# A change to a kernel

A Trainium2 kernel in Tile. Each change is traced through the code before it is run; then its result is given, and at the end why.

## The inputs

From the reference program:

~~~python
D_MODEL = 1024
BATCH = 1
SEQ = 512
DEPTH = 2
GRID_W = 64
ROPE_THETA = 10000.0
Q_BLOCK = 128
EPS = 1e-6
N_MIXERS = 2
N_MEM = 256
MEM_HEADS = 4
MEM_HEAD_DIM = 128
MEM_W = MEM_HEADS * MEM_HEAD_DIM
MLA_HEADS = 8
MLA_Q_RANK = 384
MLA_KV_RANK = 256
MLA_NOPE = 128
MLA_ROPE = 64
MLA_V = 128
MLA_IN_W = MLA_Q_RANK + MLA_KV_RANK + MLA_ROPE
GQA_HEADS = 8
GQA_KV_HEADS = 2
GQA_HEAD_DIM = 128
GQA_Q_W = GQA_HEADS * GQA_HEAD_DIM
GQA_KV_W = GQA_KV_HEADS * GQA_HEAD_DIM
GQA_IN_W = GQA_Q_W + 2 * GQA_KV_W
MIX_W = MLA_HEADS * MLA_V + MEM_W
D_FF = -(-8 * D_MODEL // (3 * 256)) * 256
kernel_name = "hybrid_mla_gqa_memory_encoder"
_drawn_inputs = setup_inputs
def setup_inputs(seed: int = 0) -> dict:
    key = jax.random.key(seed)
    ks = iter(jax.random.split(key, 32))
    n_mla = (DEPTH + 1) // 2
    n_gqa = DEPTH // 2
    def w(shape, fan_in):
        return jax.random.normal(next(ks), shape, jnp.float32) * (fan_in ** -0.5)
    def gain(shape):
        return 1.0 + 0.05 * jax.random.normal(next(ks), shape, jnp.float32)
    return {
        "x": jax.random.normal(next(ks), (BATCH, SEQ, D_MODEL), jnp.float32),
        "mem": jax.random.normal(next(ks), (BATCH, N_MEM, D_MODEL), jnp.float32),
        "mem_norm": gain((D_MODEL,)),
        "norm_mix": gain((DEPTH, D_MODEL)),
        "norm_ffn": gain((DEPTH, D_MODEL)),
        "w_out": w((DEPTH, MIX_W, D_MODEL), MIX_W),
        "w_mem_kv": w((DEPTH, D_MODEL, 2 * MEM_W), D_MODEL),
        "memq_norm": gain((DEPTH, MEM_HEAD_DIM)),
        "memk_norm": gain((DEPTH, MEM_HEAD_DIM)),
        "w_gate_up": w((DEPTH, D_MODEL, 2 * D_FF), D_MODEL),
        "w_down": w((DEPTH, D_FF, D_MODEL), D_FF),
        "mla_w_in": w((n_mla, D_MODEL, MLA_IN_W + MEM_W), D_MODEL),
        "mla_q_a_norm": gain((n_mla, MLA_Q_RANK)),
        "mla_w_q_b": w((n_mla, MLA_Q_RANK, MLA_HEADS * (MLA_NOPE + MLA_ROPE)), MLA_Q_RANK),
        "mla_kv_a_norm": gain((n_mla, MLA_KV_RANK)),
        "mla_w_kv_b": w((n_mla, MLA_KV_RANK, MLA_HEADS * (MLA_NOPE + MLA_V)), MLA_KV_RANK),
        "mla_q_norm": gain((n_mla, MLA_NOPE + MLA_ROPE)),
        "mla_k_norm": gain((n_mla, MLA_NOPE + MLA_ROPE)),
        "gqa_w_in": w((n_gqa, D_MODEL, GQA_IN_W + MEM_W), D_MODEL),
        "gqa_q_norm": gain((n_gqa, GQA_HEAD_DIM)),
        "gqa_k_norm": gain((n_gqa, GQA_HEAD_DIM)),
    }
def setup_inputs(seed=0):
    import zlib
    import numpy as np
    out = dict(_drawn_inputs(seed))
    spreads = {}
    factors = {'mem_norm': 8.0,
     'norm_mix': 5.588,
     'memq_norm': 8.0,
     'memk_norm': 8.0,
     'mla_q_a_norm': 8.0,
     'mla_kv_a_norm': 8.0,
     'mla_q_norm': 8.0,
     'mla_k_norm': 8.0,
     'gqa_q_norm': 8.0,
     'gqa_k_norm': 8.0}
    for name, (base, spread) in spreads.items():
        noise = np.random.default_rng([zlib.crc32(name.encode()), seed]).standard_normal(out[name].shape)
        drawn = base * np.exp(spread * noise) if base else spread * noise
        out[name] = __import__('jax').numpy.asarray(drawn.astype(out[name].dtype))
    for name, factor in factors.items():
        out[name] = (out[name] * factor).astype(out[name].dtype)
    return out
~~~

## The kernel

This version passes the check below. Parts that the changes do not touch are left out, as marked.

~~~python
import math
from contextlib import ExitStack
import numpy as np
import concourse.bass as bass
import concourse.tile as tile
from concourse import mybir
from concourse.masks import make_identity
from concourse._compat import with_exitstack
F32 = mybir.dt.float32
F32R = mybir.dt.float32r
I32 = mybir.dt.int32
AF = mybir.ActivationFunctionType
ALU = mybir.AluOpType
AX = mybir.AxisListType
P = 128
S = 512
D = 1024
NK = D // P
NM = 256
DFF = 2816
NF = DFF // P
EPS = 1e-6
GRID_W = 64
THETA = 10000.0
CFG = dict(mgap=3, mdel=7, warm=9, npre=(3, 3), pre=(6, 5), WC=512, mm=3, sc=3, tp=2, norm='V', G=33, T=9,
           W=7, WH=6, WF=3, RF=3, PR=4, delay=12, ssq='AV', ahead=1, gtag=('sc', 'mm', 'mm', 'mm'), LA=3, wlos='V',
           wloa='PPV', wlof='V', wlod='VP', scl='VVP', rm='VP', rad='P', hi='A', rawe='A', LW=2, tadd='V',
           r=(0.534, 0.925, 0.95, 5, 1.124, 0.86, 1.362))
G_MEM = 0
G_MIX = 8
G_FFN = 24
G_MEMQ = 40
G_MEMK = 42
G_QN = 44
G_KN = 45
G_QA = 46
G_KVA = 49
G_COLS = 51
@with_exitstack
def encoder_kernel(ctx: ExitStack, tc: tile.TileContext, a: dict, out: bass.AP):
    nc = tc.nc
    V, A, PE, GP = nc.vector, nc.scalar, nc.tensor, nc.gpsimd
    cp = ctx.enter_context(tc.tile_pool(name="cp", bufs=1))
    gp_ = ctx.enter_context(tc.tile_pool(name="gp", bufs=CFG["G"]))
    wpool = []
    def weight_pool(wide):
        if wpool:
            wpool[0][0].__exit__(None, None, None)
        guard = tc.tile_pool(name=nm("wp"), bufs=CFG["WF" if wide else "WH"], reuse_waits="tile")
        wpool[:] = [(guard, guard.__enter__(), 1024 if wide else CFG["WC"])]
    def wtile(dt, tag, bufs=None):
        return wpool[0][1].tile([P, wpool[0][2]], dt, tag=tag, name=nm(tag), **({"bufs": bufs} if bufs else {}))
    tp_ = ctx.enter_context(tc.tile_pool(name="tp", bufs=CFG["T"]))
    sp = ctx.enter_context(tc.tile_pool(name="sp", bufs=4))
    ps = ctx.enter_context(tc.tile_pool(name="ps", bufs=3, space=bass.MemoryType.PSUM))
    uid = [0]
    def nm(s):
        uid[0] += 1
        return f"{s}_{uid[0]}"
    def g4(shape=(P, 1024), dt=F32R, name="g"):
        return gp_.tile(list(shape), dt, tag="G", name=nm(name))
    def pair(dt=F32R, n=512, name="g"):
        t = g4((P, 2, 512), dt, name)
        return t[:, 0, :n], t[:, 1, :n]
    halves = {}
    def gt(shape=(P, 512), dt=F32R, kind=""):
        h = halves.pop((dt, kind), None)
        if h is None:
            h, halves[dt, kind] = pair(dt)
        if len(shape) == 2:
            return h[:, : shape[1]]
        if len(shape) == 3:
            return h.rearrange("p (a b) -> p a b", a=shape[1])
        return h.rearrange("p (a b c) -> p a b c", a=shape[1], b=shape[2])
    def tt(shape=(P, 512), dt=F32):
        return tp_.tile(list(shape), dt, tag="T", name=nm("t"))
    def pr():
        return tp_.tile([P, 512], F32, tag="pr", name=nm("pr"), bufs=CFG["PR"])
    def bank(tag):
        return ps.tile([P, 512], F32, tag=tag, name=nm(tag), bufs=CFG[tag])
    def small(n, tag, dt=F32, bufs=4):
        return sp.tile([P, 1 if n == 1 else 16], dt, tag=tag, name=nm(tag), bufs=bufs)[:, :n]
    def f(ap):
        return ap.bitcast(F32)
    weight_pool(False)
    idle = tt()
    V.memset(idle, 0.0)
    idle = idle.bitcast(mybir.dt.bfloat16)[:, :512]
    junk = cp.tile([P, P], F32, tag="junk", name="junk")
    A.activation(junk[:, :1], idle[:, :1], AF.Square)
    ib = bank("tp")
    for _ in range(CFG["warm"]):
        PE.matmul(ib, idle[:, :P], idle, start=True, stop=True)
    ident = cp.tile([P, P], F32, tag="ident", name="ident")
    make_identity(nc, ident)
    ones = cp.tile([P, 1], F32, tag="ones", name="ones")
    GP.memset(ones, 1.0)
    gains = cp.tile([P, G_COLS], F32, tag="gains", name="gains")
    nc.sync.dma_start(gains, a["gains"])
    junkv = cp.tile([P, P], F32, tag="junkv", name="junkv")
    def gcol(i):
        return gains[:, i : i + 1]
    def mm3(out, lh, rh, start, stop, skip=False):
        (lhi, llo), (rhi, rlo) = lh, rh
        PE.matmul(out, lhi, rhi, start=start, stop=False, skip_group_check=skip)
        PE.matmul(out, lhi, rlo, start=False, stop=False, skip_group_check=skip)
        PE.matmul(out, llo, rhi, start=False, stop=stop, skip_group_check=skip)
    cnt = {}
    def eng(kind):
        c = cnt.get(kind, 0)
        cnt[kind] = c + 1
        p = CFG[kind]
        return p[c % len(p)]
    phase = ["s"]
    def wsplit(raw, n, kind):
        hi, lo = wtile(F32R, "whi"), wtile(F32R, "wlo")
        A.copy(hi[:, :n], raw)
        (V if eng(kind) == "V" else GP).tensor_sub(lo[:, :n], raw, f(hi[:, :n]))
        return hi, lo
    nraw = [0]
    def load_raw(src, n):
        if wpool[0][2] == 1024:
            nraw[0] += 1
            raw = wtile(F32, "raw", CFG["RF"]) if nraw[0] % 2 and CFG["RF"] else g4(dt=F32, name="raw")
        else:
            raw = wtile(F32, "raw", CFG["W"])
        nc.sync.dma_start(raw[:, :n], src)
        return raw
    def load_w(src, n):
        return wsplit(load_raw(src, n)[:, :n], n, "wlo" + phase[0])
    def w_units(src, unit):
        n = src.shape[1] // unit
        per = max(1, wpool[0][2] // unit)
        nch = -(-n // per)
        u = 0
        for c in range(nch):
            m = (n - u + nch - c - 1) // (nch - c)
            w = load_w(src[:, u * unit : (u + m) * unit], m * unit)
            for j in range(m):
                yield wcols(w, j * unit, (j + 1) * unit)
            u += m
    def wcols(w, a0, a1):
        return w[0][:, a0:a1], w[1][:, a0:a1]
    def rsqrt(v, n):
# ... lines 145 to 151 left out
        for _ in range(2):
# ... lines 153 to 157 left out
        return y
    def token_rstd(ssq, n, d, tag):
        v = small(n, "rv")
        V.tensor_scalar(v, ssq, 1.0 / d, EPS, ALU.mult, ALU.add)
        y = rsqrt(v, n)
        r = small(2 * n, tag, bufs=1)
        V.tensor_copy(r[:, :n], y)
        V.tensor_mul(r[:, n:], y, y)
        return r[:, :n], r[:, n:]
    def head_scale(ssq, nt, nh, d, r, r2, tag="hs", bufs=3):
        n = nt * nh
        v = small(n, "rv")
# ... lines 170 to 183 left out
    def head_ssq(dst, src, nh, d):
        for h in range(nh):
            x = src[:, h * d : (h + 1) * d]
            if eng("ssq") == "A":
                A.activation(junk[:, :d], x, AF.Square, accum_out=dst[:, h : h + 1])
            else:
                V.scalar_tensor_tensor(junkv[:, :d], x, 1.0, x, ALU.mult, ALU.mult, accum_out=dst[:, h : h + 1])
    def split_gain(dst, src, g):
        if eng("hi") == "A":
            A.mul(dst[0], src, g)
        else:
            V.tensor_scalar_mul(dst[0], src, g)
        V.scalar_tensor_tensor(dst[1], src, g, f(dst[0]), ALU.mult, ALU.subtract)
    def split(dst, src):
        A.copy(dst[0], src)
        V.tensor_sub(dst[1], src, f(dst[0]))
    def acc_sq(acc, src, first):
        if first:
            A.activation(acc, src, AF.Square)
        else:
            s = tt()
            A.activation(s[:, : acc.shape[1]], src, AF.Square)
            V.tensor_add(acc, acc, s[:, : acc.shape[1]])
    def col_sums(dst, acc, nt):
        for t in range(nt):
            PE.matmul(dst[:, t : t + 1], acc[:, t * P : (t + 1) * P], ones, start=True, stop=True)
    def merge(*streams):
        live = [[off, i, g, w, False] for i, (g, w, off) in enumerate(streams)]
# ... lines 212 to 227 left out
    def pipe(stages, delay=None):
        pend = iter(())
        for head, tail in stages:
            c = 0.0
            for x in head:
                yield x
                c += x or 0.0
                if c >= (delay or CFG["delay"]):
                    y = next(pend, None)
                    if y is not None:
                        yield y
            yield from pend
            pend = tail
        yield from pend
    def run(g):
        for _ in g:
            pass
    def tsl(x, t):
        return x[0][:, t * P : (t + 1) * P], x[1][:, t * P : (t + 1) * P]
    def k_outer(outs, acts, src, ncols, tags):
        outs += [bank(tg)[:, :ncols] for tg in tags]
        nk = len(acts)
        for k, w in enumerate(w_units(src, ncols)):
            for t in range(4):
                mm3(outs[t], tsl(acts[k], t), w, k == 0, k == nk - 1)
            yield 12 * ncols / 2370
    TAGS4 = ["mm", "mm", "mm", "sc"]
    def transposes(dst, srcs):
        for i, s in enumerate(srcs):
            PE.transpose(dst[:, i * P : (i + 1) * P], s, ident)
    def rope(src, ct, st, nh, d, out):
# ... lines 259 to 275 left out
        e2.tensor_add(out.rearrange("p (h c d) -> p h c d", h=nh, c=2), m1, m2)
    def rope_tables(cs, rows, row0, d, ntab):
        t_cs = gt((P, 2, 4, d), F32) if 8 * d <= 512 else None
        if t_cs is None:
            t_c, t_s = [x.rearrange("p (t d) -> p t d", t=4) for x in pair(F32)]
        else:
            t_c, t_s = t_cs[:, 0], t_cs[:, 1]
        GP.dma_start(t_c, cs[0].rearrange("p (t d) -> p t d", t=4))
        GP.dma_start(t_s, cs[1].rearrange("p (t d) -> p t d", t=4))
        out = []
        for i in range(ntab):
            g = tt()[:, : 2 * d]
            GP.dma_start(g, rows[:, row0 + 2 * i * d : row0 + (2 * i + 2) * d])
            if t_cs is None:
                cg, sg = [x.rearrange("p (t d) -> p t d", t=4) for x in pair(F32)]
            else:
                both = gt((P, 2, 4, d), F32)
                cg, sg = both[:, 0], both[:, 1]
            GP.tensor_mul(cg, t_c, g[:, :d].unsqueeze(1).to_broadcast([P, 4, d]))
            GP.tensor_mul(sg, t_s, g[:, d : 2 * d].unsqueeze(1).to_broadcast([P, 4, d]))
            out.append((cg, sg))
        return out
    def bc_heads(ap, nh, d):
        return ap.unsqueeze(2).to_broadcast([P, nh, d])
    def scaled(src, hs, nh, d, x=None):
        x = tt()[:, : nh * d] if x is None else x
        e = GP if eng("scl") == "P" and src is x else V
        e.tensor_mul(x.rearrange("p (h d) -> p h d", h=nh), src.rearrange("p (h d) -> p h d", h=nh),
                     bc_heads(hs, nh, d))
        return x
    def raw_copy(src, n):
        x = tt()[:, :n]
        (A.copy if eng("rawe") == "A" else V.tensor_copy)(x, src)
        return x
    def heads_T(res, xs, cols, g, ntok=4):
        for c in cols:
            tb = bank("tp")
            transposes(tb, [x[:, c : c + P] for x in xs])
            q = pair()
            if g is None:
                split(q, tb)
            else:
                split_gain(q, tb, g)
            res.append(q)
            yield 0.5
    def proj2(outs, ws, acts, t, n, tag):
        b = bank(tag)[:, :n]
        for k, w in enumerate(ws):
            mm3(b, tsl(acts[k], t), w, k == 0, k == len(ws) - 1)
        outs.append(b)
    def flat_scale(x, hs, d):
        n = hs.shape[1]
        x3 = x.rearrange("p (h d) -> p h d", h=n)
        (GP if eng("scl") == "P" else V).tensor_mul(x3, x3, bc_heads(hs, n, d))
    ncnt = [0]
    def norm(p, rs):
        e = CFG["norm"][ncnt[0] % len(CFG["norm"])]
        ncnt[0] += 1
        if e == "V":
            V.tensor_scalar_mul(p, p, rs)
        elif e == "A":
            A.mul(p, p, rs)
        else:
            GP.tensor_mul(p, p, rs.to_broadcast(list(p.shape)))
    def softmax_p(sc, n, scale_ap):
        negm = small(1, "negm", bufs=6)
        V.tensor_reduce(negm, sc, AX.X, ALU.max, negate=True)
# ... lines 343 to 371 left out
    class SelfUnit:
        o = {}
        pt = {}
        def __init__(self, key, q, ready, get, otag):
            self.key, self.q, self.ready, self.get, self.otag = key, q, ready, get, otag
        def front(self):
            passes, vt, scales, out = self.get()
            q = self.q
            sc = bank("sc")
            for i, (lq, rk) in enumerate(passes):
                PE.matmul(sc, lq[:, q * P : (q + 1) * P], rk, start=i == 0, stop=i == len(passes) - 1)
            self.p = softmax_p(sc, S, None if scales is None else scales[q])
            return 0.22 * len(passes)
# ... lines 385 to 406 left out
    class MemUnit:
        o = {}
        def __init__(self, key, half, ready, get, otag):
            self.key, self.half, self.ready, self.get, self.otag = key, half, ready, get, otag
        def front(self):
# ... lines 412 to 431 left out
        def back(self):
# ... lines 433 to 442 left out
            if half == 0:
                self.o[self.key] = bank(self.otag)
            o = self.o[self.key]
            for k in range(2):
# ... lines 447 to 450 left out
    def hd(v, h):
        return v[0][:, h * P : (h + 1) * P], v[1][:, h * P : (h + 1) * P]
    r_mem, r2_mem, acc_m = [], [], []
    def mem_part(l, c, outs):
        outs += [bank("mm"), bank("mm")]
        m = None
        per = CFG["WC"] // NM
        for k, w in enumerate(w_units(a["w_mkv"][l, c], 512)):
            if k % per == 0:
                n = min(per, NK - k) * NM
# ... lines 461 to 464 left out
            if l == c == 0:
                if k == 0:
                    acc_m.append(gt(dt=F32)[:, :NM])
                acc_sq(acc_m[0], m[:, (k % per) * NM : (k % per + 1) * NM], k == 0)
            for t in range(2):
                mm3(outs[t], tsl(h, t), w, k == 0, k == NK - 1)
            yield 1.3
    def mem_stages(l, kts, vts):
        xs, ssqs = [], []
        def k_head():
            outs = []
            yield from mem_part(l, 0, outs)
            xs.extend(raw_copy(o, 512) for o in outs)
            ssq = small(8, "ssqm")
            for t in range(2):
                head_ssq(ssq[:, 4 * t : 4 * t + 4], xs[t], 4, P)
            ssqs.append(ssq)
        def k_tail():
            if l == 0:
                mst = bank("tp")
                col_sums(mst, acc_m[0], 2)
                for x, y in zip((r_mem, r2_mem), token_rstd(mst[:, :2], 2, D, "rmem")):
                    x.append(y)
            hs = head_scale(ssqs[0], 2, 4, P, r_mem[0], r2_mem[0])
            for t in range(2):
                flat_scale(xs[t], hs[:, 4 * t : 4 * t + 4], P)
            for _ in range(CFG["mgap"]):
                yield 0.01
            for pr in range(2):
                tb = bank("tp")
                transposes(tb, [xs[t][:, (2 * pr + j) * P : (2 * pr + j + 1) * P] for j in range(2) for t in range(2)])
                kt = pair()
                split_gain(kt, tb, gcol(G_MEMK + l))
                for j in range(2):
                    kts.append((kt[0][:, j * NM : (j + 1) * NM], kt[1][:, j * NM : (j + 1) * NM]))
                yield 0.5
        def v_head():
            outs = []
            yield from mem_part(l, 1, outs)
            for t in range(2):
                v = pair()
                split_gain(v, outs[t], r_mem[0][:, t : t + 1])
                vts.append(v)
        return [(k_head(), k_tail()), (v_head(), iter(()))]
    OTAG = ("mm", "mm", "mm", "sc")
    def out_block(l, c, kp, bs, ts, acts):
        w = list(w_units(a["w_out"][l, c, kp], 512))
        for t in ts:
            for j in range(2):
                i = 2 * kp + j
                mm3(bs[t], tsl(acts[i], t), w[j], i == 0, i == 11)
    def out_prefix(l, acts, banks, n, tag, ready):
        while not ready():
            yield None
        banks += [bank(tag) for _ in range(n)]
        for kp in range(3):
            out_block(l, 0, kp, banks, range(n), acts)
            yield 1.36 * n
    def x_T(X, k):
        tb = bank("tp")
        transposes(tb, [X[t][:, k * P : (k + 1) * P] for t in range(4)])
        return tb
    def add_x(X, c, bs, sq, first=None):
        for t in range(4):
            xc = X[t][:, c * 512 : (c + 1) * 512]
            V.tensor_add(xc, bs[t], xc)
            A.activation(tt(), xc, AF.Square, accum_out=sq[:, 4 * c + t : 4 * c + t + 1])
    def w_out(l, acts, banks, X, g0):
        sq = small(8, f"sq{l}", bufs=1)
        if l == 0:
            for t in range(4):
                X[t] = g4(dt=F32, name="x")
                nc.sync.dma_start(X[t], a["x"][t])
        R = [[g4((P, 2, 512), F32, "hr") for _ in range(2)] for _ in range(2)]
        ops = {}
        def rows(c):
            for k in range(4):
                A.mul(R[c][k // 2][:, k % 2], x_T(X, 4 * c + k), gcol(g0 + 4 * c + k))
            return [[r[:, :, h * 256 : (h + 1) * 256] for r in R[c]] for h in range(2)]
        def operand(name, src):
            ops[name] = []
            for i in range(2):
                o = g4((P, 2, 2, 256), name="op")
                split((o[:, 0], o[:, 1]), src[i])
                ops[name].append(o)
        def sums(x, y):
            o = g4((P, 2, 512), F32, "hs").rearrange("p a (b c) -> p (a b) c", b=2)
            o = [o[:, 2 * i : 2 * i + 2] for i in range(2)]
            for i in range(2):
                V.tensor_sub(o[i], x[i], y[i]) if y is not None else None
            return o
        for c in range(2):
            if c == 0:
                bs = list(banks) + [bank(OTAG[t]) for t in range(len(banks), 4)]
                rest = list(range(len(banks), 4))
                for kp in range(3):
                    out_block(l, 0, kp, bs, rest, acts)
                for kp in range(3, 6):
                    out_block(l, 0, kp, bs, range(4), acts)
            else:
                bs = [bank(x) for x in ("sc", "sc", "mm", "mm")]
                for kp in range(6):
                    out_block(l, 1, kp, bs, range(4), acts)
                    if kp == 1:
                        a11, a21 = rows(0)
                        operand("A11", a11)
                        s3 = sums(a11, a21)
                        operand("S3", s3)
            add_x(X, c, bs, sq)
        a12, a22 = rows(1)
        operand("A12", a12)
        s1 = g4((P, 2, 2, 256), F32, "hs")
        for i in range(2):
            V.tensor_add(s1[:, i], a21[i], a22[i])
        s1 = [s1[:, i] for i in range(2)]
        operand("S1", s1)
        s2 = sums(s1, a11)
        operand("S2", s2)
        operand("A22", a22)
        operand("S4", sums(a12, s2))
        tot = small(4, "sqt")
        V.tensor_add(tot, sq[:, :4], sq[:, 4:])
        r, _ = token_rstd(tot, 4, D, f"rf{l}")
        return ops, r
    PROD = ["P1", "P7", "P2", "P5", "P6", "P4", "P3"]
    AOP = dict(P1="A11", P7="S3", P2="A12", P5="S1", P6="S2", P4="A22", P3="S4")
    def ffn(l, X, ops, r, emit):
        phase[0] = "f"
        NG = 6
        raws = {}
        AT = [g4((P, 2, 512), F32, "at") for _ in range(NF // 2)]
        def width(g):
            return 512 if g < 5 else 256
        def ntile(g):
            return 2 if g < 5 else 1
        def load_q(g, q):
            if g < NG:
                src = [a["w_gu"][l, g, q, i] for i in range(2)] if g < 5 else [a["w_gl"][l, q]]
                raws[g, q] = [load_raw(x, 1024) for x in src]
        def tadd(o, x, y):
            (V if eng("tadd") == "V" else GP).tensor_sub(o, x, y)
        def prep(g, p, i):
            b11, b12, b21, b22 = [raws[g, q][i] if (g, q) in raws else None for q in range(4)]
            if p == "P1":
                src = b11
            elif p == "P7":
                tadd(b11, b12, b11)
                tadd(b12, b22, b12)
                src = b12
            elif p == "P2":
                src = b21
            elif p == "P5":
                src = b11
            elif p == "P6":
                tadd(b11, b22, b11)
                src = b11
            elif p == "P4":
                tadd(b11, b21, b11)
                src = b11
            else:
                src = b22
            return wsplit(src, 1024, "wlof")
        steps = [(g, p, i) for g in range(NG) for p in PROD for i in range(ntile(g))]
        ready = {}
        nprep = [0]
        def ahead(n):
            while nprep[0] < min(n, len(steps)):
                g, p, i = steps[nprep[0]]
                if i == 0:
                    for q in {"P1": [1, 3], "P7": [2], "P5": []}.get(p, []):
                        if (g, q) not in raws:
                            load_q(g, q)
                    if p == "P6":
                        load_q(g + 1, 0)
                    if p == "P3":
                        load_q(g + 1, 1)
                ready[g, p, i] = prep(g, p, i)
                nprep[0] += 1
        load_q(0, 0)
        st = {}
        def two():
            return [tt() for _ in range(2)]
        def act_T(g, act):
            n = width(g)
            for j in range(n // P):
                fb = 4 * g + j
                tb = bank("tp")
                transposes(tb, [act[t][:, j * P : (j + 1) * P] for t in range(4)])
                A.copy(AT[fb // 2][:, fb % 2], tb)
        def post(g, p):
            n = width(g)
            if p == "P1":
                st["p1"] = two()
                for t in range(2):
                    A.copy(st["p1"][t][:, :n], st["A"][t])
            elif p == "P7":
                st["p7"] = two()
                for t in range(2):
                    A.copy(st["p7"][t][:, :n], st["B"][t])
            elif p == "P2":
                st["gs"] = [pr(), pr()]
                for t in range(2):
                    A.activation(st["gs"][t][:, :n], st["A"][t], AF.Silu, scale=r[:, t : t + 1])
            elif p == "P5":
                st["p5"] = two()
                for t in range(2):
                    A.copy(st["p5"][t][:, :n], st["C"][t])
                    GP.tensor_add(st["p5"][t][:, :n], st["p5"][t][:, :n], st["p7"][t][:, :n])
            elif p == "P6":
                for t in range(2):
                    w, z = st["p1"][t][:, :n], st["p5"][t][:, :n]
                    V.tensor_add(w, st["D"][t], w)
                    GP.tensor_add(z, z, w)
            elif p == "P4":
                for t in range(2):
                    w, z, q = [st[x][t][:, :n] for x in ("p1", "p5", "p7")]
                    V.tensor_add(q, st["B"][t], w)
                    A.activation(q, q, AF.Silu, scale=r[:, 2 + t : 3 + t])
                    V.scalar_tensor_tensor(z, z, r[:, 2 + t : 3 + t], q, ALU.mult, ALU.mult)
            else:
                for t in range(2):
                    w, q = st["p1"][t][:, :n], st["gs"][t][:, :n]
                    V.tensor_add(w, st["C"][t], w)
                    V.scalar_tensor_tensor(w, w, r[:, t : t + 1], q, ALU.mult, ALU.mult)
                return [st["p1"][0], st["p1"][1], st["p5"][0], st["p5"][1]]
        BANK = dict(P1="A", P7="B", P2="A", P5="C", P6="D", P4="B", P3="C")
        pend = None
        s = 0
        for g in range(NG):
            n = width(g)
            for p in PROD:
                bk = BANK[p]
                first = p in ("P1", "P7", "P5", "P6")
                if first:
                    st[bk] = [bank(x)[:, :n] for x in ("mm", "sc")]
                for i in range(ntile(g)):
                    ahead(s + 1 + CFG["LW"])
                    hi, lo = ready.pop((g, p, i))
                    per = 1024 // n
                    for j in range(per):
                        k = i * per + j
                        o = ops[AOP[p]][k // 2]
                        for t in range(2):
                            lh = o[:, 0, k % 2, t * P : (t + 1) * P], o[:, 1, k % 2, t * P : (t + 1) * P]
                            mm3(st[bk][t], lh, (hi[:, j * n : (j + 1) * n], lo[:, j * n : (j + 1) * n]),
                                first and k == 0, k == 3, skip=p in ("P2", "P4", "P3"))
                    s += 1
                act = post(g, p)
                if p == "P1" and pend is not None:
                    act_T(g - 1, pend)
                    pend = None
            pend = act
        sq = small(8, f"sd{l}", bufs=1)
        ws = {}
        def load_d(c, kp):
            if kp < NF // 2:
                ws[c, kp] = load_w(a["w_dn"][l, c, kp], 1024)
        asp = {}
        def split_a(kp):
            if kp < NF // 2 and kp not in asp:
                hi, lo = g4(name="ah"), g4(name="al")
                x = AT[kp].rearrange("p a b -> p (a b)")
                A.copy(hi, x)
                (V if eng("wlod") == "V" else GP).tensor_sub(lo, x, f(hi))
                asp[kp] = (hi, lo)
        for kp in range(2):
            split_a(kp)
            load_d(0, kp)
        act_T(NG - 1, pend)
        for c in range(2):
            bs = [bank(x) for x in ("mm", "sc", "mm", "sc")]
            for kp in range(NF // 2):
                split_a(kp + 2)
                if (c, kp) not in ws:
                    load_d(c, kp)
                hi, lo = ws.pop((c, kp))
                ah, al = asp[kp]
                for t in range(4):
                    for j in range(2):
                        cs_ = slice(j * 512 + t * P, j * 512 + (t + 1) * P)
                        mm3(bs[t], (ah[:, cs_], al[:, cs_]), (hi[:, j * 512 : (j + 1) * 512], lo[:, j * 512 : (j + 1) * 512]),
                            kp == j == 0, kp == NF // 2 - 1 and j == 1)
                if c == 0 and kp + 2 < NF // 2 and (c, kp + 2) not in ws:
                    load_d(c, kp + 2)
                elif c == 1 and kp + 1 < NF // 2:
                    load_d(c, kp + 1)
                if c == 1 and kp == 2:
                    emit(0)
            if c == 0:
                load_d(1, 0)
            if l == 0:
                add_x(X, c, bs, sq)
            else:
                for t in range(4):
                    xc = X[t][:, c * 512 : (c + 1) * 512]
                    V.tensor_add(xc, bs[t], xc)
                    nc.sync.dma_start(out[t * P : (t + 1) * P, c * 512 : (c + 1) * 512], xc)
        emit(1)
        phase[0] = "a"
        if l == 0:
            tot = small(4, "sqt")
            V.tensor_add(tot, sq[:, :4], sq[:, 4:])
            return tot
    MSC = P ** -0.5
    QSC = 192 ** -0.5
    R = CFG["r"]
    h0 = []
    cb = [bank(t) for t in ("mm", "mm", "mm", "sc", "sc")]
    xts = []
    def load_x(k):
        if k < NK:
            xt = gt(dt=F32, kind="x")
            nc.sync.dma_start(xt, a["xT"][k])
            xts.append(xt)
    acc_x = gt(dt=F32)
    load_x(0)
    for k in range(NK):
        ws = list(w_units(a["w_cin"][k], P))
        load_x(k + 1)
        xt = xts[k]
# ... lines 785 to 834 left out
        hs = head_scale(sk, 4, 1, 64, r0, r02)
# ... lines 836 to 843 left out
    def kma_tail():
        yield from heads_T(mq, xa, [64, 64 + P], gcol(G_MEMQ))
        tb = bank("tp")
        transposes(tb, [kr_[0][:, t * P : (t + 1) * P] for t in range(4)])
        kpe.extend(pair())
        split(kpe, tb)
        yield 0.5
    def kmb_head():
        ob = []
        yield from k_outer(ob, h0, a["w_kmb"], 256, TAGS4)
        xb.extend(raw_copy(o, 256) for o in ob)
        for t in range(4):
            head_ssq(smq[:, 8 + 2 * t : 10 + 2 * t], xb[t], 2, P)
        phase[0] = "a"
    kh, qh, qp, vt = [], [], [], []
    COLS = [h * P for h in range(4)]
    def q_group(g, tag, qxs, pxs):
        ws = list(w_units(a["w_qb"][g], 384))
# ... lines 862 to 880 left out
        hs = small(16, "hs", bufs=3)
# ... lines 882 to 901 left out
        ws = list(w_units(a["w_kvb"][g], 512))
# ... lines 903 to 915 left out
        hs = head_scale(ssq, 4, 2, P, rkv, rkv2)
# ... lines 917 to 919 left out
    def pe_T(prs):
        for h in range(2):
            tb = bank("tp")
            transposes(tb, [prs[t][:, h * P : (h + 1) * P] for t in range(4)])
            q = gt(kind="qp")
            A.copy(q, tb)
            V.tensor_sub(q[64:], tb[64:], f(q[64:]))
            qp.append(q)
            yield 0.5
    def group_stages(g, tag):
        xq, xk, xp = [], [], []
        def kv_head():
            while g > CFG["ahead"] and outs[2 * (g - CFG["ahead"]) - 1] is None:
                yield None
            yield from kv_group(g, tag, xk)
        return [(q_group(g, tag, xq, xp), chain(heads_T(qh, xq, [0, P], gcol(G_QN)), pe_T(xp))),
                (kv_head(), heads_T(kh, xk, [0, P], gcol(G_KN)))]
    def chain(*gs):
        for g in gs:
            yield from g
    outs = [None] * 12
    done = [0]
    def head0(h):
        def get():
            if outs[h] is None:
                outs[h] = pair()
            passes = [(qh[h][0], kh[h][0]), (qh[h][1], kh[h][0]), (qh[h][0], kh[h][1]),
                      (qp[h], kpe[0]), (qp[h], kpe[1])]
            g = h // 2
            return passes, [hd(v, h % 2) for v in vt[4 * g : 4 * g + 4]], None, outs[h]
        def ready():
            return min(len(qh), len(kh), len(qp)) > h and len(vt) >= 4 * (h // 2) + 4 and len(kpe) == 2
        return [SelfUnit((0, h), q, ready, get, "sc") for q in range(4)]
    mkt, mvt, sq0 = [], [], []
    def memhead(l, h, mq_, mkt_, mvt_, scales, outs_):
        def get():
            if outs_[8 + h] is None:
                outs_[8 + h] = pair()
            return mq_[h], mkt_[h], [hd(v, h) for v in mvt_], scales(h), outs_[8 + h]
        def ready():
            return len(mq_) > h and len(mkt_) > h and len(mvt_) == 2
        return [MemUnit((l, h), half, ready, get, "sc") for half in range(2)]
    def scales0(h):
        if not sq0:
            v = small(16, "rv")
            o = small(16, "sq0", bufs=1)
# ... lines 966 to 971 left out
            V.tensor_mul(o4, y.rearrange("p (c t h) -> p c t h", c=2, t=4), r4)
            sq0.append(o4)
        return sq0[0][:, h // 2, :, h % 2]
    banks = []
    def mem_first():
        while len(xb) < 4:
            yield None
        yield 0.0
    units = []
    for h in range(8):
        units += head0(h)
    for h in range(4):
        units += memhead(0, h, mq, mkt, mvt, scales0, outs)
    merge((units_stream(units), R[0], 0),
          (pipe([(kma_head(), kma_tail()), (kmb_head(), heads_T(mq, xb, [0, P], gcol(G_MEMQ)))]
                + [st for g in range(4) for st in group_stages(g, CFG["gtag"][g])]), R[1], 0),
          (chain(mem_first(), pipe(mem_stages(0, mkt, mvt), CFG["mdel"])), R[2], R[3]),
          (out_prefix(0, outs, banks, CFG["npre"][0], "mm", lambda: (0, CFG["pre"][0]) in fin and len(mvt) == 2), 1, 0))
    X = [None] * 4
    weight_pool(True)
    h1 = []
    hs, r = w_out(0, outs, banks, X, G_FFN)
    def emit0(c):
        for k in range(4):
            h = pair()
            split_gain(h, x_T(X, 4 * c + k), gcol(G_MIX + 8 + 4 * c + k))
            h1.append(h)
    sq1 = ffn(0, X, hs, r, emit0)
    weight_pool(False)
    tab_q1, tab_k1 = rope_tables(a["rope_gqa"], a["rows"], 384, 128, 2)
    rr = []
    kh1, vt1, qh1, mq1, qsc = [], [], [], [], []
    def gin(outs_, i):
        return k_outer(outs_, h1, a["w_gin"][i], 512, TAGS4)
    kvo, krs = [], []
    def kv1_head():
        o = []
        yield from gin(o, 0)
        kvo.extend(raw_copy(x, 512) for x in o)
        r1, r12 = token_rstd(sq1, 4, D, "r1")
        r1s = small(4, "r1s", bufs=1)
        V.tensor_scalar_mul(r1s, r1, MSC)
        rr.extend((r1, r12, r1s))
        ssq = small(8, "ssq")
        for t in range(4):
            head_ssq(ssq[:, 2 * t : 2 * t + 2], kvo[t], 2, P)
        hs = head_scale(ssq, 4, 2, P, r1, r12)
        for t in range(4):
            v = gt((P, 2, 256))
            split_gain((v[:, 0], v[:, 1]), kvo[t][:, 256:], r1[:, t : t + 1])
            vt1.append((v[:, 0], v[:, 1]))
            x = kvo[t][:, :256]
            flat_scale(x, hs[:, 2 * t : 2 * t + 2], P)
            krs.append(rope(x, tab_k1[0][:, t], tab_k1[1][:, t], 2, P, None))
    def q1_head(c, xs):
        qo = []
        yield from gin(qo, 2 + c)
        ssq = small(16, "ssq")
        qo = [raw_copy(x, 512) for x in qo]
        for t in range(4):
            head_ssq(ssq[:, 4 * t : 4 * t + 4], qo[t], 4, P)
            xs.append(rope(qo[t], tab_q1[0][:, t], tab_q1[1][:, t], 4, P, None))
        qsc.append(head_scale(ssq, 4, 4, P, rr[2], rr[1], f"qs{c}", 1))
    smem = []
    qmo = []
    def qm1_head():
        o = []
        yield from gin(o, 1)
        qmo.extend(raw_copy(x, 512) for x in o)
        sq = small(16, "ssq")
        for t in range(4):
            head_ssq(sq[:, 4 * t : 4 * t + 4], qmo[t], 4, P)
        smem.append(head_scale(sq, 4, 4, P, rr[2], rr[1], "smem", 1))
    COLS = [h * P for h in range(4)]
    outs1 = [None] * 12
    def head1(h):
        kv = h // 4
        def get():
            if outs1[h] is None:
                outs1[h] = pair()
            k, q, sc = kh1[kv], qh1[h], qsc[kv]
            passes = [(q[0], k[0]), (q[1], k[0]), (q[0], k[1])]
            return (passes, [hd(v, kv) for v in vt1],
                    [sc[:, 4 * t + h % 4 : 4 * t + h % 4 + 1] for t in range(4)], outs1[h])
        return [SelfUnit((1, h), q, lambda: len(qh1) > h, get, "sc") for q in range(4)]
    xq0, xq1 = [], []
    mkt1, mvt1 = [], []
    banks = []
    units = []
    for h in range(8):
        units += head1(h)
    for h in range(4):
        units += memhead(1, h, mq1, mkt1, mvt1, lambda h: smem[0].rearrange("p (t h) -> p t h", t=4)[:, :, h], outs1)
    kv_s = [(kv1_head(), heads_T(kh1, krs, [0, P], None))]
    q_s = [(q1_head(0, xq0), heads_T(qh1, xq0, COLS, None)), (q1_head(1, xq1), heads_T(qh1, xq1, COLS, None))]
    qm_s = [(qm1_head(), heads_T(mq1, qmo, COLS, gcol(G_MEMQ + 1)))]
    m_s = mem_stages(1, mkt1, mvt1)
    merge((units_stream(units), R[4], 0),
          (pipe(kv_s + q_s + qm_s + m_s), R[5], 0),
          (out_prefix(1, outs1, banks, CFG["npre"][1], "mm", lambda: (1, CFG["pre"][1]) in fin and len(mvt1) == 2), 1, 0))
    weight_pool(True)
    hs, r = w_out(1, outs1, banks, X, G_FFN + 8)
    def emit1(c):
        pass
    ffn(1, X, hs, r, emit1)
    wpool[0][0].__exit__(None, None, None)
def _rope_const(seq, dim):
    rows = seq // GRID_W
    row = np.repeat(np.arange(rows, dtype=np.float32), GRID_W)
    col = np.tile(np.arange(GRID_W, dtype=np.float32), rows)
    ax = dim // 2
    inv = np.float32(THETA) ** (-np.arange(0, ax, 2, dtype=np.float32) / np.float32(ax))
    inv = inv.astype(np.float32)
    ar = (row[:, None] * inv).astype(np.float32)
    ac = (col[:, None] * inv).astype(np.float32)
    c = np.concatenate([np.cos(ar), np.cos(ar), np.cos(ac), np.cos(ac)], 1).astype(np.float32)
    s = np.concatenate([-np.sin(ar), np.sin(ar), -np.sin(ac), np.sin(ac)], 1).astype(np.float32)
    cs = np.stack([c, s])
    return np.ascontiguousarray(cs.reshape(2, 4, P, dim).transpose(0, 2, 1, 3).reshape(2, P, 4 * dim))
def _swap(g):
    e = g.shape[0] // 4
    return g.reshape(2, 2, e)[:, ::-1].reshape(-1)
def _pk(w, n):
    k, c = w.shape
    return w.reshape(k // (P * n), n, P, c).transpose(0, 2, 1, 3).reshape(k // (P * n), P, n * c)
def _cols(v):
    return v.reshape(-1, P).T
def _layout(i):
# ... lines 1100 to 1110 left out
    q2, q2s = np.tile(qn[P:], 2), np.tile(_swap(qn[P:]), 2)
    rows = np.concatenate([q2, q2s, kn[P:], _swap(kn[P:]), gq, _swap(gq), gk, _swap(gk)])
    arr["rows"] = np.broadcast_to(rows, (P, rows.shape[0]))
    arr["rope_mla"] = _rope_const(S, 64)
    arr["rope_mla2"] = np.tile(arr["rope_mla"].reshape(2, P, 4, 1, 64), (1, 1, 1, 2, 1)).reshape(2, P, 512)
# ... lines 1116 to 1127 left out
    arr["x"] = x.reshape(4, P, D)
    w = i["w_out"]
    arr["w_out"] = w.reshape(2, 6, 2, P, 2, 512).transpose(0, 4, 1, 3, 2, 5).reshape(2, 2, 6, P, 1024)
    w = i["w_gate_up"].reshape(2, 2, 4, P, 2, DFF)
    m = w[..., :2560].reshape(2, 2, 2, 2, P, 2, 5, 512)
    arr["w_gu"] = m.transpose(0, 6, 1, 5, 2, 4, 3, 7).reshape(2, 5, 4, 2, P, 1024)
    arr["w_gl"] = w[..., 2560:].transpose(0, 1, 4, 3, 2, 5).reshape(2, 4, P, 1024)
    w = i["w_down"].reshape(2, NF // 2, 2, P, 2, 512)
    arr["w_dn"] = w.transpose(0, 4, 1, 3, 2, 5).reshape(2, 2, NF // 2, P, 1024)
    w = i["gqa_w_in"][0]
    arr["w_gin"] = np.stack([_pk(w[:, c : c + 512], NK)[0] for c in (1024, 1536, 0, 512)])
    return {k: np.ascontiguousarray(v) for k, v in arr.items()}
def kernel(**inputs):
    import concourse.bacc as _bacc
    import concourse.tile as _tile
    from concourse import mybir as _mybir
    from concourse.bass_utils import run_bass_kernel_spmd as _run
    lay = _layout({k: np.asarray(v) for k, v in inputs.items()})
    nc = _bacc.Bacc("TRN2", target_bir_lowering=False, num_devices=1)
    arrays, aps = {}, {}
    for name, v in lay.items():
        arrays[f"in_{name}"] = v
        aps[name] = nc.dram_tensor(f"in_{name}", v.shape, _mybir.dt.from_np(v.dtype), kind="ExternalInput").ap()
    out = nc.dram_tensor("out", (S, D), F32, kind="ExternalOutput").ap()
# ... lines 1152 to 1156 left out
~~~

## The check

Each version is built for the chip and then run in the instruction-level simulator with its race detector on. The run must end, and the outputs must be finite and agree with the reference within bounds. A version can fail by a data race, a semaphore race, a deadlock, NaN or inf, wrong values, a read of memory that it has not written, or a refusal by the build. The simulator fills memory that was never written with NaN and refuses most reads of bytes that still belong to an earlier tile. Tile gives a tile its slot at its first write; tiles of one tag take their slots in the order in which the code first writes them, while other ready work may be reordered; a deadlock over slots is found when the kernel is built. The race detector takes semaphore waits and drains, with what follows from them, as order. Queue order serves between TensorE's matmuls and transposes, except in the row-tile case below; on another engine it does not order a compute instruction's write after an earlier compute instruction's read, whatever the distance. It also counts as data races, when nothing orders them, two engines on one PSUM bank and 32-partition quadrant, reads included; two matmuls from different row tiles of one tiling mode into one bank and quadrant; and two Pool instructions in which different Q7 cores both read or both write the same 16 partitions, the cores being counted from each operand's start partition. A wait on an engine's compute instruction covers its earlier compute instructions. Most reads of SBUF or PSUM bytes last written under another tensor's name are refused, padding included.

## Change 1, to the kernel above

~~~diff
--- before.py
+++ after.py
@@ -82,6 +82,7 @@
         return sp.tile([P, 1 if n == 1 else 16], dt, tag=tag, name=nm(tag), bufs=bufs)[:, :n]
     def f(ap):
         return ap.bitcast(F32)
+    sp.tile([P, 16], F32, tag="pad", name="pad", bufs=1)
     weight_pool(False)
     idle = tt()
     V.memset(idle, 0.0)
@@ -507,19 +508,18 @@
                 vts.append(v)
         return [(k_head(), k_tail()), (v_head(), iter(()))]
     OTAG = ("mm", "mm", "mm", "sc")
-    def out_block(l, c, kp, bs, ts, acts):
-        w = list(w_units(a["w_out"][l, c, kp], 512))
+    def out_block(bs, ts, acts, kp, w):
         for t in ts:
             for j in range(2):
                 i = 2 * kp + j
                 mm3(bs[t], tsl(acts[i], t), w[j], i == 0, i == 11)
+            yield 1.36
     def out_prefix(l, acts, banks, n, tag, ready):
         while not ready():
             yield None
         banks += [bank(tag) for _ in range(n)]
         for kp in range(3):
-            out_block(l, 0, kp, banks, range(n), acts)
-            yield 1.36 * n
+            yield from out_block(banks, range(n), acts, kp, list(w_units(a["w_out"][l, 0, kp], 512)))
     def x_T(X, k):
         tb = bank("tp")
         transposes(tb, [X[t][:, k * P : (k + 1) * P] for t in range(4)])
@@ -529,70 +529,78 @@
             xc = X[t][:, c * 512 : (c + 1) * 512]
             V.tensor_add(xc, bs[t], xc)
             A.activation(tt(), xc, AF.Square, accum_out=sq[:, 4 * c + t : 4 * c + t + 1])
-    def w_out(l, acts, banks, X, g0):
+    def w_out(l, acts, banks, X, g0, early):
         sq = small(8, f"sq{l}", bufs=1)
-        if l == 0:
-            for t in range(4):
-                X[t] = g4(dt=F32, name="x")
-                nc.sync.dma_start(X[t], a["x"][t])
         R = [[g4((P, 2, 512), F32, "hr") for _ in range(2)] for _ in range(2)]
-        ops = {}
-        def rows(c):
+        rows = [[[r[:, :, h * 256 : (h + 1) * 256] for r in R[c]] for h in range(2)] for c in range(2)]
+        tmp = {}
+        def scale_rows(c):
             for k in range(4):
                 A.mul(R[c][k // 2][:, k % 2], x_T(X, 4 * c + k), gcol(g0 + 4 * c + k))
-            return [[r[:, :, h * 256 : (h + 1) * 256] for r in R[c]] for h in range(2)]
-        def operand(name, src):
-            ops[name] = []
+        def operand(src):
+            res = []
             for i in range(2):
                 o = g4((P, 2, 2, 256), name="op")
                 split((o[:, 0], o[:, 1]), src[i])
-                ops[name].append(o)
-        def sums(x, y):
-            o = g4((P, 2, 512), F32, "hs").rearrange("p a (b c) -> p (a b) c", b=2)
-            o = [o[:, 2 * i : 2 * i + 2] for i in range(2)]
+                res.append(o)
+            return res
+        def sums(x, y, op):
+            o = g4((P, 2, 2, 256), F32, "hs")
+            o = [o[:, i] for i in range(2)]
             for i in range(2):
-                V.tensor_sub(o[i], x[i], y[i]) if y is not None else None
+                op(o[i], x[i], y[i])
             return o
-        for c in range(2):
-            if c == 0:
-                bs = list(banks) + [bank(OTAG[t]) for t in range(len(banks), 4)]
-                rest = list(range(len(banks), 4))
-                for kp in range(3):
-                    out_block(l, 0, kp, bs, rest, acts)
-                for kp in range(3, 6):
-                    out_block(l, 0, kp, bs, range(4), acts)
-            else:
-                bs = [bank(x) for x in ("sc", "sc", "mm", "mm")]
-                for kp in range(6):
-                    out_block(l, 1, kp, bs, range(4), acts)
-                    if kp == 1:
-                        a11, a21 = rows(0)
-                        operand("A11", a11)
-                        s3 = sums(a11, a21)
-                        operand("S3", s3)
-            add_x(X, c, bs, sq)
-        a12, a22 = rows(1)
-        operand("A12", a12)
-        s1 = g4((P, 2, 2, 256), F32, "hs")
-        for i in range(2):
-            V.tensor_add(s1[:, i], a21[i], a22[i])
-        s1 = [s1[:, i] for i in range(2)]
-        operand("S1", s1)
-        s2 = sums(s1, a11)
-        operand("S2", s2)
-        operand("A22", a22)
-        operand("S4", sums(a12, s2))
-        tot = small(4, "sqt")
-        V.tensor_add(tot, sq[:, :4], sq[:, 4:])
-        r, _ = token_rstd(tot, 4, D, f"rf{l}")
-        return ops, r
+        def get(name):
+            (a11, a21), (a12, a22) = rows
+            if name == "A11":
+                return operand(a11)
+            if name == "S3":
+                return operand(sums(a11, a21, V.tensor_sub))
+            if name == "A12":
+                scale_rows(1)
+                return operand(a12)
+            if name == "S1":
+                tmp["S1"] = sums(a21, a22, V.tensor_add)
+                return operand(tmp["S1"])
+            if name == "S2":
+                tmp["S2"] = sums(tmp["S1"], a11, V.tensor_sub)
+                return operand(tmp["S2"])
+            if name == "A22":
+                return operand(a22)
+            return operand(sums(a12, tmp["S2"], V.tensor_sub))
+        n = len(banks)
+        steps = [(0, kp, range(n if kp < 3 else 0, 4)) for kp in range(6)] + [(1, kp, range(4)) for kp in range(6)]
+        ws = []
+        for i, (c, kp, ts) in enumerate(steps):
+            for c2, kp2, _ in steps[len(ws) : i + 1 + CFG["LW"]]:
+                ws.append(list(w_units(a["w_out"][l, c2, kp2], 512)))
+            if kp == 0:
+                bs = list(banks) + [bank(OTAG[t]) for t in range(n, 4)] if c == 0 else \
+                    [bank(x) for x in ("sc", "sc", "mm", "mm")]
+            if c == 1 and kp == 1:
+                scale_rows(0)
+            if i + CFG["LW"] >= len(steps):
+                early(get)
+            run(out_block(bs, ts, acts, kp, ws[i]))
+            if c == 0 and kp == 1 and l == 0:
+                for t in range(4):
+                    X[t] = g4(dt=F32, name="x")
+                    nc.sync.dma_start(X[t], a["x"][t])
+            if kp == 5:
+                add_x(X, c, bs, sq)
+        def stats():
+            tot = small(4, "sqt")
+            V.tensor_add(tot, sq[:, :4], sq[:, 4:])
+            return token_rstd(tot, 4, D, f"rf{l}")[0]
+        return stats
     PROD = ["P1", "P7", "P2", "P5", "P6", "P4", "P3"]
     AOP = dict(P1="A11", P7="S3", P2="A12", P5="S1", P6="S2", P4="A22", P3="S4")
-    def ffn(l, X, ops, r, emit):
+    def ffn(l, X, acts, banks, g0, emit):
         phase[0] = "f"
         NG = 6
         raws = {}
-        AT = [g4((P, 2, 512), F32, "at") for _ in range(NF // 2)]
+        ops = {}
+        AT = {}
         def width(g):
             return 512 if g < 5 else 256
         def ntile(g):
@@ -630,6 +638,8 @@
         def ahead(n):
             while nprep[0] < min(n, len(steps)):
                 g, p, i = steps[nprep[0]]
+                if g == i == 0:
+                    ops[p] = getop[0](AOP[p])
                 if i == 0:
                     for q in {"P1": [1, 3], "P7": [2], "P5": []}.get(p, []):
                         if (g, q) not in raws:
@@ -640,7 +650,15 @@
                         load_q(g + 1, 1)
                 ready[g, p, i] = prep(g, p, i)
                 nprep[0] += 1
-        load_q(0, 0)
+        getop = [None]
+        def early(get):
+            if getop[0] is None:
+                getop[0] = get
+                load_q(0, 0)
+                ahead(1)
+            else:
+                ahead(2)
+        stats = w_out(l, acts, banks, X, g0, early)
         st = {}
         def two():
             return [tt() for _ in range(2)]
@@ -648,6 +666,8 @@
             n = width(g)
             for j in range(n // P):
                 fb = 4 * g + j
+                if fb % 2 == 0:
+                    AT[fb // 2] = g4((P, 2, 512), F32, "at")
                 tb = bank("tp")
                 transposes(tb, [act[t][:, j * P : (j + 1) * P] for t in range(4)])
                 A.copy(AT[fb // 2][:, fb % 2], tb)
@@ -703,13 +723,15 @@
                     per = 1024 // n
                     for j in range(per):
                         k = i * per + j
-                        o = ops[AOP[p]][k // 2]
+                        o = ops[p][k // 2]
                         for t in range(2):
                             lh = o[:, 0, k % 2, t * P : (t + 1) * P], o[:, 1, k % 2, t * P : (t + 1) * P]
                             mm3(st[bk][t], lh, (hi[:, j * n : (j + 1) * n], lo[:, j * n : (j + 1) * n]),
                                 first and k == 0, k == 3, skip=p in ("P2", "P4", "P3"))
                     s += 1
                 act = post(g, p)
+                if g == 0 and p == "P7":
+                    r = stats()
                 if p == "P1" and pend is not None:
                     act_T(g - 1, pend)
                     pend = None
@@ -990,13 +1012,12 @@
     X = [None] * 4
     weight_pool(True)
     h1 = []
-    hs, r = w_out(0, outs, banks, X, G_FFN)
     def emit0(c):
         for k in range(4):
             h = pair()
             split_gain(h, x_T(X, 4 * c + k), gcol(G_MIX + 8 + 4 * c + k))
             h1.append(h)
-    sq1 = ffn(0, X, hs, r, emit0)
+    sq1 = ffn(0, X, outs, banks, G_FFN, emit0)
     weight_pool(False)
     tab_q1, tab_k1 = rope_tables(a["rope_gqa"], a["rows"], 384, 128, 2)
     rr = []
@@ -1070,10 +1091,9 @@
           (pipe(kv_s + q_s + qm_s + m_s), R[5], 0),
           (out_prefix(1, outs1, banks, CFG["npre"][1], "mm", lambda: (1, CFG["pre"][1]) in fin and len(mvt1) == 2), 1, 0))
     weight_pool(True)
-    hs, r = w_out(1, outs1, banks, X, G_FFN + 8)
     def emit1(c):
         pass
-    ffn(1, X, hs, r, emit1)
+    ffn(1, X, outs1, banks, G_FFN + 8, emit1)
     wpool[0][0].__exit__(None, None, None)
 def _rope_const(seq, dim):
     rows = seq // GRID_W
~~~

### Trace

1. The diff, hunk by hunk.
 - `sp.tile([P, 16], ..., tag="pad")`: a new one-slot tag of 64 B per partition that nothing writes or reads.
 - `out_block` becomes a generator that takes its weights as `w` and yields after each `t`. `out_prefix` delegates to it.
 - `w_out`: X loads move to after step (0,1), weights are loaded `LW`=2 steps ahead, operands are built on demand by `get`, and `early` is called from i=10. It returns `stats`.
 - `ffn`: runs `w_out` itself, `ahead` builds `ops[p]` at g=0, i=0, AT tiles are created in `act_T`, and `r` comes after P7.
 - The callers pass `outs`, `banks` and the gain offset.

2. Is an unwritten `pad` tile a fault? It has no reader, so no NaN comes from it. A slot is given at first write, and this tile has none. The growth is at most 64 B plus alignment. The total cannot be formed, since tags in omitted helpers are unseen. The large printed parts are G 33·4096=135168, narrow weights 19·2048=38912, T 18432 and pr 8192. They sum to 200704, against about 212992 usable by the Trainium skill's SBUF page. The constants add under 2 KiB and the small tags are at most 64 B a slot, so nothing printed points to an overflow.

3. Do the new yields in `out_prefix` hold weight slots against other streams? The prefix holds two `whi` and two `wlo` of WH=6 across three yields. Layer 0 starts it when `(0, 6)` is in `fin` and `len(mvt) == 2`. Head 6 is in group 3, whose `ready` needs qh, kh, qp and vt of that group, so `q_group` and `kv_group` have finished loading, and so has `mem_part`. In layer 1 the memory stages are last in the pipe and `len(mvt1) == 2` needs their end. No other stream takes weights then. The condition itself closes this one.

4. Does interleaving disturb the prefix sums? Its three banks are tag `mm` with mm=3. The remaining units were created with `"sc"`, and transposes use `tp`. A start flag clears bits in its own bank only (the Trainium skill, PSUM page), so the partial sums survive the yields. `units_stream` and `merge` are left out, but the banks do not depend on their order.

5. Steps in `w_out`, n=3: (0,0..2) run t=3 only, (0,3..5) run t=0..3, and (1,0..5) run all. For t=3, i==0 starts at kp=0; for t=0..2 the prefix already issued i=0..5. Stop comes at i==11. Every output gets twelve products once.

6. Wide weight slots, WF=3 for `whi` and `wlo`. Each `a["w_out"][l,c,kp]` is 1024 wide with unit 512, so per=2 and nch=1: one tile pair per step.
 - i=0 loads ws[0..2], three slots.
 - i=1 loads ws[3] over ws[0], whose matmuls were emitted at i=0.
 - i=9 loads ws[11] over ws[8].
 - i=10: nothing is left to load. `ahead(1)` makes P1/0 over ws[9].
 - i=11: `ahead(2)` makes P1/1 over ws[10].
 - ffn s=0: `ahead(3)` makes P7/0 over ws[11], whose block was emitted.
 The live set is exactly three at each point, and every reused slot has its readers earlier in the code. No cycle.

7. Raw slots: `load_raw` alternates tag `raw` (RF=3) and G. The wide calls before `load_q(0, 0)` number 12, old and new, so each pair's i=0 tile takes `raw` if the count began even. At i=10 the pairs (0,0), (0,1), (0,3) take three `raw` and three G slots. P7 then requests (0,2): its DMA waits for a `raw` slot. Does its releaser need that DMA? `b12[0]` is last read by P7/0's `wsplit`, which reads b12 and b22 only. Its `whi` slot comes from ws[11]. Those instructions are on other engines and need nothing from the waiting DMA. With the opposite parity the same holds for i=1: P7/1 needs P1/0's weight slot, freed by P1 matmuls that read only A11 and ready weights.

8. G slots (33).
 - At i=10: at most 12 outs, 4 X, 2 of R[0], 2 for A11, 3 raw: 23.
 - After i=11 the outs go free.
 - By the S4 operand: 4 X, at most 4 R, 14 operands, up to 3 `hs`, about 5 raw: 30. S1 and R[0] are already finished by then, so it is lower in fact, near 27.
 - First AT write is in g=1 at P1, when all `getop` calls have been emitted and R is dead.
 - At g=4, P1: 4 X, 14 operands, 8 AT, about 5 raw: 31, against the old layout's equal figure. Old AT tiles also took slots at first write, so moving `tile()` leaves that peak unchanged. AT[10] is first written in `act_T(5)` with fb=20.

9. X loads: four G tiles are written by DMA at i=1, first read by `add_x` at i=5. Tile's dependency orders the read. Should a DMA wait for a G slot, the slot is freed by attention work emitted earlier, and ws[0..3] were queued before it. Layer 1 reuses the filled X.

10. Are the operands right? A11=a11, S3=a11-a21, A12=a12, S1=a21+a22, S2=S1-a11, A22=a22, S4=a12-S2: identical to the removed lines. `scale_rows(0)` runs at (1,1), after `add_x(X, 0, ...)` wrote columns 0..511. `scale_rows(1)` is called by P2's `getop` at s=2, after the i=11 `add_x` wrote the rest. P5 asks for S1 after A12, so R[1] is written. P6 finds `tmp["S1"]` and P3 finds `tmp["S2"]`. Shapes: `o[i]` is [P,2,256], as are the row views. P1's operand is built before its matmul, since `ahead(1)` ran at i=10.

11. Is `r` bound before use? `post` closes over ffn's local `r`. P1 and P7 posts do not name it. `r = stats()` runs after P7 at g=0, and P2's post is the first reader. `sq` columns 0..7 come from both `add_x` calls. Tag `sq0` is shared with `scales0`, whose readers are all emitted inside the earlier `merge`.

12. PSUM: c=1 requests sc, sc, mm, mm after `add_x` for c=0 is emitted. In ffn, A takes one mm and one sc; `scale_rows(1)` cycles the two `tp` banks, each released by its `A.mul`. Its transposes wait for `add_x`, which reads finished banks. No engine waits on later PE work. All matmuls keep full 128 rows, so row tiles do not enter.

13. `phase[0] = "f"` now precedes `w_out`, so `wlo` subtraction there is on VectorE rather than mostly Pool. Its operands are SBUF and its arithmetic is the same.

14. No fault was found. The riskiest new access is the P1 weight preparation inside the last projection steps, with three slots all live; `steps[len(ws) : i + 1 + CFG["LW"]]` and the calls `ahead(1)`, `ahead(2)` keep it at three. The remaining doubt is slot pressure in G and the unwritten `pad`. The forecast is a pass.

Verdict before the run: it passes the check (chance of passing: 82 in 100).

### Result

The version passed the check. It also gave the right result on a Trainium2 chip.

## Why change 1 passed

A near version deadlocked:

~~~text
DeadlockException: Deadlock detected!
Tile raw_922_3893 (needed by I-3894, InstDMACopy from kernel.py::128) is waiting for a slot of tag 'raw' of pool 'wp_857' (bufs=3); all of that tag's slots are held by raw_910_3867, raw_914_3877, raw_916_3881.
If the tiles on a line above must be live at the same time, raise bufs= for their tag or give some of them another tag.
  line 1174, in kernel: with _tile.TileContext(nc) as tc:
~~~

From that version to this one (the hunks that bear on the fault; one other is left out):

~~~diff
--- before.py
+++ after.py
@@ -509,6 +509,5 @@
         return [(k_head(), k_tail()), (v_head(), iter(()))]
     OTAG = ("mm", "mm", "mm", "sc")
-    def out_block(l, c, kp, bs, ts, acts):
-        w = list(w_units(a["w_out"][l, c, kp], 512))
+    def out_block(bs, ts, acts, kp, w):
         for t in ts:
             for j in range(2):
@@ -570,25 +569,24 @@
                 return operand(a22)
             return operand(sums(a12, tmp["S2"], V.tensor_sub))
-        for c in range(2):
-            if c == 0:
-                bs = list(banks) + [bank(OTAG[t]) for t in range(len(banks), 4)]
-                rest = list(range(len(banks), 4))
-                for kp in range(3):
-                    run(out_block(l, 0, kp, bs, rest, acts))
-                    if kp == 1 and l == 0:
-                        for t in range(4):
-                            X[t] = g4(dt=F32, name="x")
-                            nc.sync.dma_start(X[t], a["x"][t])
-                for kp in range(3, 6):
-                    run(out_block(l, 0, kp, bs, range(4), acts))
-            else:
-                bs = [bank(x) for x in ("sc", "sc", "mm", "mm")]
-                for kp in range(6):
-                    run(out_block(l, 1, kp, bs, range(4), acts))
-                    if kp == 1:
-                        scale_rows(0)
-                    elif kp in (3, 4):
-                        early(get)
-            add_x(X, c, bs, sq)
+        n = len(banks)
+        steps = [(0, kp, range(n if kp < 3 else 0, 4)) for kp in range(6)] + [(1, kp, range(4)) for kp in range(6)]
+        ws = []
+        for i, (c, kp, ts) in enumerate(steps):
+            for c2, kp2, _ in steps[len(ws) : i + 1 + CFG["LW"]]:
+                ws.append(list(w_units(a["w_out"][l, c2, kp2], 512)))
+            if kp == 0:
+                bs = list(banks) + [bank(OTAG[t]) for t in range(n, 4)] if c == 0 else \
+                    [bank(x) for x in ("sc", "sc", "mm", "mm")]
+            if c == 1 and kp == 1:
+                scale_rows(0)
+            if i + CFG["LW"] >= len(steps):
+                early(get)
+            run(out_block(bs, ts, acts, kp, ws[i]))
+            if c == 0 and kp == 1 and l == 0:
+                for t in range(4):
+                    X[t] = g4(dt=F32, name="x")
+                    nc.sync.dma_start(X[t], a["x"][t])
+            if kp == 5:
+                add_x(X, c, bs, sq)
         def stats():
             tot = small(4, "sqt")
@@ -658,7 +656,7 @@
                 getop[0] = get
                 load_q(0, 0)
+                ahead(1)
+            else:
                 ahead(2)
-            else:
-                ahead(3)
         stats = w_out(l, acts, banks, X, g0, early)
         st = {}
~~~

The risk was slot order on tag `raw`, with `RF=3`. Wide loads alternate between `raw` and G. `early` loads b11, b12 and b22, which takes three `raw` slots. The first to come free is b12[0]'s, after the P7/0 prep.

The near version called `early` after `kp` 3, when ten projection loads were emitted. Loads 11, 13 and 15 became `raw_910_3867`, `raw_914_3877` and `raw_916_3881`. `out_block` for `kp` 4 then loaded its weight as load 17, `raw_922_3893`. Counting the tile names gives exactly that.

That copy needs b12[0]'s slot. Freeing it takes P7/0's `wsplit`, whose `whi` tile comes after the `kp` 4 `whi` in that tag's order. The `kp` 4 `whi` needs `raw_922_3893`. That closes the cycle; the message names only its `raw` part, and the `whi` link is derived from the code.

In this version `steps[len(ws) : i + 1 + CFG["LW"]]` emits the last projection load at i=9. `if i + CFG["LW"] >= len(steps)` holds `early` back until i=10, so no projection load follows the three held tiles. `ahead(1)` and `ahead(2)` keep `whi` at its three slots.

The deciding rule, that tiles of one tag are first written in code order, is the check's statement. The chip result was correct.

The trace in hindsight. The forecast was right. Step 6 decided it: ws[11] is loaded at i=9, "nothing is left to load" at i=10, and three weight slots are live throughout. Step 7 added the 12 wide calls before `load_q(0, 0)` and the three held `raw` slots, but did not say that a projection load behind them would deadlock.

Step 7 is false in "`wsplit`, which reads b12 and b22 only": `wsplit` reads b12 alone; b22 is read by `tadd`. Its parity doubt closes in code: `nraw` starts at 0 for layer 0 and, after 12 + 44 + 22 = 78 loads, is even again for layer 1.

Step 3 rested partly on the left-out lines of `q_group`, `kv_group` and `mem_part`, and step 8 on "about 5 raw". The pass settles the G pressure and the unwritten `pad` for this build.

To carry over. When next-phase loads are moved ahead into a loop that still loads its own tiles from the same tag, list that tag's first writes in code order. Check that no loop load comes after tiles that hold all of the tag's slots and that only a later step of the next phase frees.
